# A change to a kernel

A Trainium2 kernel in Tile for eight cores. Each change is traced through the code before it is run; then its result is given, and at the end why.

## The reference

~~~python
import jax, jax.numpy as jnp
from jax import lax
import numpy as np
D_MODEL = 1024
BATCH = 1
SEQ = 512
DEPTH = 1
HEAD_DIM = 64
FOX_HEADS = 8
SWA_Q_HEADS = 8
SWA_KV_HEADS = 2
SWA_GROUP = SWA_Q_HEADS // SWA_KV_HEADS
WINDOW = 128
Q_BLOCK = 128
D_FF = 2816
ROPE_THETA = 10000.0
RMS_EPS = 1e-6
FOX_WIDTH = FOX_HEADS * HEAD_DIM
SWA_Q_WIDTH = SWA_Q_HEADS * HEAD_DIM
SWA_KV_WIDTH = SWA_KV_HEADS * HEAD_DIM
IN_SPLIT_SIZES = (FOX_WIDTH, FOX_WIDTH, FOX_WIDTH, FOX_HEADS, SWA_Q_WIDTH, SWA_KV_WIDTH, SWA_KV_WIDTH, D_MODEL, D_MODEL)
IN_COLS = sum(IN_SPLIT_SIZES)
kernel_name = "hybrid_fox_swa_sink_macaron"
def rms_norm(x, g):
    xf = x.astype(jnp.float32)
    y = xf * lax.rsqrt(jnp.mean(xf * xf, axis=-1, keepdims=True) + RMS_EPS) * g.astype(jnp.float32)
    return y.astype(x.dtype)
def swiglu(h, w_gate, w_up, w_down):
    return (jax.nn.silu(h @ w_gate) * (h @ w_up)) @ w_down
def rope_tables(seq_len, dtype):
    inv_freq = 1.0 / (ROPE_THETA ** (jnp.arange(0, HEAD_DIM, 2, dtype=jnp.float32) / HEAD_DIM))
    ang = jnp.arange(seq_len, dtype=jnp.float32)[:, None] * inv_freq[None, :]
    return jnp.cos(ang).astype(dtype), jnp.sin(ang).astype(dtype)
def apply_rope(x, cos, sin):
    x1, x2 = jnp.split(x, 2, axis=-1)
    c = cos[None, :, None, :]
    s = sin[None, :, None, :]
    return jnp.concatenate([x1 * c - x2 * s, x2 * c + x1 * s], axis=-1)
def fox_attention(q, k, v, log_f):
    B, S, H, dh = q.shape
    nb = S // Q_BLOCK
    scale = dh ** -0.5
    cum = jnp.cumsum(log_f, axis=1).transpose(0, 2, 1)
    qb = q.reshape(B, nb, Q_BLOCK, H, dh).transpose(1, 0, 2, 3, 4)
    cb = cum.reshape(B, H, nb, Q_BLOCK).transpose(2, 0, 1, 3)
    key_pos = jnp.arange(S)
    def block(args):
        i, q_i, c_i = args
        s = jnp.einsum('bqhd,bkhd->bhqk', q_i, k).astype(jnp.float32) * scale
        s = s + (c_i[..., :, None] - cum[:, :, None, :])
        q_pos = i * Q_BLOCK + jnp.arange(Q_BLOCK)
        causal = key_pos[None, :] <= q_pos[:, None]
        s = jnp.where(causal, s, -jnp.inf)
        p = jax.nn.softmax(s, axis=-1).astype(v.dtype)
        return jnp.einsum('bhqk,bkhd->bqhd', p, v)
    out = lax.map(block, (jnp.arange(nb), qb, cb))
    return out.transpose(1, 0, 2, 3, 4).reshape(B, S, H * dh)
def swa_sink_attention(q, k, v, sinks):
    B, S, Hq, dh = q.shape
    nb = S // WINDOW
    scale = dh ** -0.5
    qb = q.reshape(B, nb, WINDOW, SWA_KV_HEADS, SWA_GROUP, dh)
    def band(t):
        tb = t.reshape(B, nb, WINDOW, SWA_KV_HEADS, dh)
        prev = jnp.pad(tb, ((0, 0), (1, 0), (0, 0), (0, 0), (0, 0)))[:, :-1]
        return jnp.concatenate([prev, tb], axis=2)
    kb, vb = band(k), band(v)
    s = jnp.einsum('bnqhgd,bnkhd->bnhgqk', qb, kb).astype(jnp.float32) * scale
    q_off = jnp.arange(WINDOW)[:, None] + WINDOW
    k_off = jnp.arange(2 * WINDOW)[None, :]
    diff = q_off - k_off
    in_window = (diff >= 0) & (diff < WINDOW)
    exists = (jnp.arange(nb)[:, None] * WINDOW + k_off - WINDOW) >= 0
    mask = in_window[None] & exists[:, None, :]
    s = jnp.where(mask[None, :, None, None], s, -jnp.inf)
    sink = jnp.broadcast_to(sinks.astype(jnp.float32).reshape(1, 1, SWA_KV_HEADS, SWA_GROUP, 1, 1), s.shape[:-1] + (1,))
    p = jax.nn.softmax(jnp.concatenate([s, sink], axis=-1), axis=-1)[..., :-1].astype(v.dtype)
    out = jnp.einsum('bnhgqk,bnkhd->bnqhgd', p, vb)
    return out.reshape(B, S, Hq * dh)
def hybrid_mixer(h, w_in, forget_bias, sinks, w_branch_fox, w_branch_swa, w_out, cos, sin):
    B, S, _ = h.shape
    proj = h @ w_in
    cuts = [int(c) for c in np.cumsum(IN_SPLIT_SIZES)[:-1]]
    q_a, k_a, v_a, f_a, q_b, k_b, v_b, gate_a, gate_b = jnp.split(proj, cuts, axis=-1)
    log_f = jax.nn.log_sigmoid(f_a.astype(jnp.float32) + forget_bias.astype(jnp.float32))
    o_a = fox_attention(q_a.reshape(B, S, FOX_HEADS, HEAD_DIM), k_a.reshape(B, S, FOX_HEADS, HEAD_DIM),
                        v_a.reshape(B, S, FOX_HEADS, HEAD_DIM), log_f)
    qr = apply_rope(q_b.reshape(B, S, SWA_Q_HEADS, HEAD_DIM), cos, sin)
    kr = apply_rope(k_b.reshape(B, S, SWA_KV_HEADS, HEAD_DIM), cos, sin)
    o_b = swa_sink_attention(qr, kr, v_b.reshape(B, S, SWA_KV_HEADS, HEAD_DIM), sinks)
    merged = jax.nn.sigmoid(gate_a) * (o_a @ w_branch_fox) + jax.nn.sigmoid(gate_b) * (o_b @ w_branch_swa)
    return merged @ w_out
def setup_float32(seed: int = 0) -> dict:
    key = jax.random.key(0)
    ks = jax.random.split(key, 20)
    f32 = jnp.float32
    def dense(k, fan_in, fan_out):
        return jax.random.normal(k, (DEPTH, fan_in, fan_out), f32) * fan_in ** -0.5
    def gain(k):
        return 1.0 + 0.05 * jax.random.normal(k, (DEPTH, D_MODEL), f32)
    return {
        "x": jax.random.normal(ks[0], (BATCH, SEQ, D_MODEL), f32),
        "ffn1_pre_g": gain(ks[1]),
        "ffn1_post_g": gain(ks[2]),
        "ffn1_w_gate": dense(ks[3], D_MODEL, D_FF),
        "ffn1_w_up": dense(ks[4], D_MODEL, D_FF),
        "ffn1_w_down": dense(ks[5], D_FF, D_MODEL),
        "mix_pre_g": gain(ks[6]),
        "mix_post_g": gain(ks[7]),
        "w_in": dense(ks[8], D_MODEL, IN_COLS),
        "fox_forget_bias": 1.0 + 3.0 * jax.random.uniform(ks[9], (DEPTH, FOX_HEADS), f32),
        "swa_sinks": 0.5 * jax.random.normal(ks[10], (DEPTH, SWA_Q_HEADS), f32),
        "w_branch_fox": dense(ks[11], FOX_WIDTH, D_MODEL),
        "w_branch_swa": dense(ks[12], SWA_Q_WIDTH, D_MODEL),
        "w_out": dense(ks[13], D_MODEL, D_MODEL),
        "ffn2_pre_g": gain(ks[14]),
        "ffn2_post_g": gain(ks[15]),
        "ffn2_w_gate": dense(ks[16], D_MODEL, D_FF),
        "ffn2_w_up": dense(ks[17], D_MODEL, D_FF),
        "ffn2_w_down": dense(ks[18], D_FF, D_MODEL),
    }
def reference_float32(x, ffn1_pre_g, ffn1_post_g, ffn1_w_gate, ffn1_w_up, ffn1_w_down,
              mix_pre_g, mix_post_g, w_in, fox_forget_bias, swa_sinks,
              w_branch_fox, w_branch_swa, w_out,
              ffn2_pre_g, ffn2_post_g, ffn2_w_gate, ffn2_w_up, ffn2_w_down):
    S = x.shape[1]
    cos, sin = rope_tables(S, x.dtype)
    for l in range(DEPTH):
        h = swiglu(rms_norm(x, ffn1_pre_g[l]), ffn1_w_gate[l], ffn1_w_up[l], ffn1_w_down[l])
        x = x + 0.5 * rms_norm(h, ffn1_post_g[l])
        h = hybrid_mixer(rms_norm(x, mix_pre_g[l]), w_in[l], fox_forget_bias[l], swa_sinks[l],
                         w_branch_fox[l], w_branch_swa[l], w_out[l], cos, sin)
        x = x + rms_norm(h, mix_post_g[l])
        h = swiglu(rms_norm(x, ffn2_pre_g[l]), ffn2_w_gate[l], ffn2_w_up[l], ffn2_w_down[l])
        x = x + 0.5 * rms_norm(h, ffn2_post_g[l])
    return x
_drawn_inputs = setup_float32
def setup_float32(seed=0):
    import zlib
    import numpy as np
    out = dict(_drawn_inputs(seed))
    spreads = {}
    factors = {'swa_sinks': 8.0, 'ffn2_post_g': 3.62}
    for name, (base, spread) in spreads.items():
        noise = np.random.default_rng([zlib.crc32(name.encode()), seed]).standard_normal(out[name].shape)
        drawn = base * np.exp(spread * noise) if base else spread * noise
        out[name] = __import__('jax').numpy.asarray(drawn.astype(out[name].dtype))
    for name, factor in factors.items():
        out[name] = (out[name] * factor).astype(out[name].dtype)
    return out
def setup_inputs():
    return {k: jnp.asarray(v).astype(jnp.bfloat16) for k, v in setup_float32(0).items()}
def reference(**inputs):
    out = reference_float32(**{k: v.astype(jnp.float32) for k, v in inputs.items()})
    return jax.tree.map(lambda v: v.astype(jnp.bfloat16), out)
~~~

## The kernel

This version passes the check below. Parts that the changes do not touch are left out, as marked.

~~~python
import numpy as np
from concourse import bass, mybir
ACT = mybir.ActivationFunctionType
ALU = mybir.AluOpType
AX = mybir.AxisListType
BF = mybir.dt.bfloat16
F32 = mybir.dt.float32
CORES = ("core_a", "core_b", "hbm")
P = 128
D, KT = 1024, 8
NQ, T, TO = 4, 128, 16
FF, FP = 352, 384
EPS = 1e-6
def input_shard_spec():
    spec = {}
    for n in ("ffn1", "ffn2"):
        spec[n + "_w_gate"] = (None, None, CORES)
        spec[n + "_w_up"] = (None, None, CORES)
        spec[n + "_w_down"] = (None, CORES, None)
    spec["w_branch_fox"] = (None, None, CORES)
    spec["w_branch_swa"] = (None, None, CORES)
    spec["w_out"] = (None, CORES, None)
# ... lines 23 to 30 left out
class Streams:
    def __init__(self):
        self.live, self.free, self.done, self.n = [], {}, {}, 0
        self.queue, self.held = [], False
        self.slots = {"mm": [0.0] * 4, "sc": [0.0] * 2, "tr": [0.0], "st": [0.0]}
# ... lines 36 to 44 left out
    def spawn(self, gen, t=0.0):
        self.live.append([t, self.n, gen])
        self.n += 1
    def run(self):
        parked = []
        while self.live or parked or self.queue:
            self.live.sort(key=lambda s: (s[0], s[1]))
            if self.queue and not self.held:
                pe = self.free.get("PE", 0.0)
                best = min(self.queue, key=lambda e: (max(pe, e[0][0]), e[1]))
                at = max(pe, best[0][0])
                if not self.live or at <= self.live[0][0]:
                    self.queue.remove(best)
                    best[0][0] = at
                    self.live.insert(0, best[0])
                    self.held = True
            if not self.live:
                raise RuntimeError("streams wait for events nobody sets: %s" % [p[1] for p in parked])
# ... lines 63 to 69 left out
            if kind == "at":
                cur[0] = max(cur[0], what[1])
            elif kind == "spawn":
                self.spawn(what[1], cur[0])
            elif kind == "get":
# ... lines 75 to 77 left out
            elif kind == "put":
# ... lines 79 to 85 left out
            elif kind == "set":
# ... lines 87 to 91 left out
            elif kind == "wait":
# ... lines 93 to 97 left out
            else:
                start = max(cur[0], self.free.get(kind, 0.0))
                self.free[kind] = start + what[1]
                cur[0] = start + what[1] + what[2]
def V(n, c=1.04):
    return ("DVE", 70 + n * c, 170.0)
def A(n):
    return ("ACT", 75 + n * 0.833, 200.0)
def G(n):
    return ("POOL", n, 100.0)
def M(n, cols=T, lat=200.0):
    return ("PE", n * max(29.0, cols / 1.95 + 2.5), lat)
def NET(kb):
    return ("NET", kb * 22.7, 650.0)
def kernel(tc, ins, outs):
    nc = tc.nc
    out = outs[0]
    rope_d = nc.inline_tensor(rope_const())
    E = mybir.EngineType
    with (
        tc.sbuf_pool(name="persist", bufs=1) as per,
        tc.sbuf_pool(name="work", bufs=4) as wk,
        tc.psum_pool(name="ps", bufs=1) as ps,
    ):
        def mm_ps(shape):
            return ps.tile(shape, F32, name="mm", tag="mm", bufs=4)
        def sc_ps(shape, dt=F32):
            return ps.tile(shape, dt, name="sc", tag="sc", bufs=2)
        def tr_ps(shape, dt=BF):
            return ps.tile(shape, dt, name="tr", tag="tr", bufs=1)
        def st_ps(shape, dt=F32):
            return ps.tile(shape, dt, name="st", tag="st", bufs=1)
        Q = range(NQ)
        snd_rs = [per.tile([P, 8, P], BF, name=f"srs{q}") for q in Q]
        rcv_rs = [[per.tile([P, 8, P], BF, name=f"rrs{l}{q}") for q in Q] for l in range(3)]
        snd_ag = [[per.tile([P, P], BF, name=f"sag{l}{q}") for q in Q] for l in range(4)]
        rcv_ag = [[per.tile([P, 8, P], BF, name=f"rag{l}{q}") for q in Q] for l in range(4)]
        snd_o = [per.tile([P, P], BF, name=f"so{q}") for q in Q]
        rcv_o = [per.tile([P, 8, P], BF, name=f"ro{q}") for q in Q]
        shared = [t[:] for l in rcv_rs + rcv_ag for t in l] + [t[:] for t in rcv_o]
        gu = [[per.tile([P, KT, FP], BF, name=f"gu{l}{j}") for j in range(2)] for l in range(2)]
        wd = [per.tile([P, 3, D], BF, name=f"wd{l}") for l in range(2)]
        wp = per.tile([P, KT, 4, P], BF, name="wp")
        wv = per.tile([P, KT, 129], BF, name="wv")
        wb = per.tile([P, 8, P], BF, name="wb")
        wo = per.tile([P, D], BF, name="wo")
# ... lines 144 to 149 stand in the diff
        eps = per.tile([P, 1], F32, name="eps")
        ident = per.tile([P, P], BF, name="ident")
        swap = per.tile([P, P], BF, name="swap")
        ones = per.tile([P, P], BF, name="ones")
        maskc = per.tile([P, P], BF, name="maskc")
        maskpc = per.tile([P, 2 * P], F32, name="maskpc")
        tri = per.tile([P, P], F32, name="tri")
        qf = per.tile([P, 512], BF, name="qf")
        kf = per.tile([P, 512], BF, name="kf")
        qs = per.tile([P, 512], BF, name="qs")
        ks = per.tile([P, 512], BF, name="ks")
        vsb = per.tile([P, 4, P], BF, name="vsb")
        C = per.tile([P, 512], F32, name="C")
        nsk = per.tile([P, 2], F32, name="nsk")
        fbf = per.tile([P, 1], F32, name="fbf")
        gsig = [per.tile([P, 2, T], F32, name=f"gsig{q}") for q in Q]
        xres = [per.tile([P, P], F32, name=f"xres{q}") for q in Q]
        def load_gu(l, eng):
            n = ("ffn1", "ffn2")[l]
            for j, w in enumerate(("_w_gate", "_w_up")):
                for kk in (0, 4):
                    eng.dma_start(
                        out=gu[l][j][:, kk : kk + 4, 0:FF],
                        in_=ins[n + w][0].rearrange("(k p) f -> p k f", p=P)[:, kk : kk + 4, :],
                    )
        def load_wd(l, eng):
# ... lines 176 to 214 stand in the diff
            )
        nc.vector.memset(ident[:], 0.0)
        tri_fill(ident[:], ALU.not_equal, 1.0)
        nc.vector.memset(eps[:], EPS)
        nc.vector.memset(ones[:], 1.0 / D)
        for j in range(2):
            nc.vector.memset(gu[0][j][:, :, FF:FP], 0.0)
        nc.vector.memset(wd[0][96:128, 2, :], 0.0)
        nc.vector.memset(maskc[:], 0.0)
        tri_fill(maskc[:], ALU.is_ge, -1e38)
        nc.vector.memset(maskpc[:], 0.0)
        tri_fill(maskpc[:, 0:P], ALU.is_gt, -1e38, sign=-1)
        tri_fill(maskpc[:, P : 2 * P], ALU.is_ge, -1e38)
        nc.vector.memset(tri[:], -1.0)
        tri_fill(tri[:], ALU.is_ge, 0.0, sign=-1)
        for j in range(2):
            nc.gpsimd.memset(gu[1][j][:, :, FF:FP], 0.0)
        nc.gpsimd.memset(wd[1][96:128, 2, :], 0.0)
        for t in (qf, kf, qs, ks):
            nc.gpsimd.memset(t[64:128, :], 0.0)
        for b in (0, 64):
            nc.gpsimd.tensor_copy(swap[:, b : b + 32], ident[:, b + 32 : b + 64])
# ... lines 237 to 243 stand in the diff
            def a2a(dst, src):
                s = next(sems)
                inc = cc.remote_dma_broadcast_einops(
                    dst[:], src[:], remote_sem=s, rearrange="R p S f -> S p R f"
                )
                cc.wait_inc(s, inc, acquire=[dst[:]])
            def allgather(dst, src):
                s = next(sems)
                inc = cc.remote_dma_broadcast_einops(dst[:], src, remote_sem=s, repeat="R p f -> S p R f")
                cc.wait_inc(s, inc, acquire=[dst[:]])
            def gain(i):
                return gT[:, 8 * i : 8 * i + 8].unsqueeze(2).broadcast_to([P, 8, TO])
            def v3(ap):
# ... lines 257 to 284 stand in the diff
                yield M(1, 48)
                nc.vector.tensor_copy(gT[:, 8:48], g[:, 8:48])
                yield V(40)
                yield ("put", "st")
                for i in (1, 5):
# ... lines 290 to 296 stand in the diff
                yield G(500)
            def agr(l, q):
                ag = rcv_ag[l][q]
# ... lines 300 to 306 stand in the diff
                            pt[:, j, :], gu[l][w][:, k, P * j : P * j + P], rhs(k), start=k == 0, stop=k == KT - 1
                        )
                        if k in (3, 7):
                            yield M(4, lat=0.0)
                return pt
            def ffn(l, q, prio, src, post, nxt):
                tag = f"{l}{q}"
                yield ("wait", f"ag{src}{q}")
                yield ("get", "mm")
                yield ("lock", (prio, q))
# ... lines 317 to 329 stand in the diff
                    yield ("get", "mm")
                    pd = mm_ps([P, 2, T])
                    for e in range(2):
                        m = 2 * i + e
                        for j in range(3):
                            nc.tensor.matmul(
                                pd[:, e, :], wd[l][:, j, m * P : (m + 1) * P], hT[:, j, :], start=j == 0, stop=j == 2
                            )
                    yield M(6, lat=0.0)
# ... lines 339 to 350 stand in the diff
                    nc.scalar.activation(s[:], i[:], f, bias=b, scale=sc)
                    yield A(3 * T)
# ... lines 353 to 359 stand in the diff
                nc.vector.tensor_tensor(hT[:], cs[0][:], pu[:], ALU.mult)
# ... lines 361 to 366 stand in the diff
                yield ("PE", 0.0, 200.0)
                if i % 2:
                    nc.vector.tensor_copy(o, a)
                    yield V(2 * T)
                else:
                    nc.scalar.activation(o, a, ACT.Copy)
                    yield A(2 * T)
                yield ("put", "mm")
                yield ("set", ev)
            def rstd(src, name):
                sq = wk.tile([P, P], BF, name="sq", bufs=4)
                nc.scalar.activation(sq[:], src, ACT.Square)
                yield A(P)
                yield ("get", "st")
                st = st_ps([P, TO])
                for m in range(8):
                    nc.tensor.matmul(st[:], ones[:], sq[:, m * TO : (m + 1) * TO], start=m == 0, stop=m == 7)
                yield M(8, 32)
                r = wk.tile([P, TO], F32, name=name, bufs=4)
                nc.scalar.activation(r[:], st[:], ACT.Ln, bias=eps[:])
                yield A(TO)
                yield ("put", "st")
                nc.scalar.activation(r[:], r[:], ACT.Exp, scale=-0.5)
                yield A(TO)
                return r
            def prenorm(l, q, pre, ev):
                xg = wk.tile([P, P], F32, name="xg")
                nc.vector.tensor_tensor(v3(xg[:]), v3(xres[q][:]), gain(pre), ALU.mult)
                yield ("DVE", 203.0, 0.0)
                r = yield from rstd(xres[q][:], "r2")
                nc.vector.tensor_tensor(v3(snd_ag[l][q][:]), v3(xg[:]), bc(r[:]), ALU.mult)
                yield V(P)
                allgather(rcv_ag[l][q], snd_ag[l][q][:])
                yield NET(32)
                yield ("set", ev)
            def exchange(l, q, rs, post, nxt):
                for i in range(4):
                    yield ("wait", f"{rs}{i}")
# ... lines 405 to 407 left out
                a4 = wk.tile([P, 4, P], BF, name="a4", bufs=3)
                a2 = wk.tile([P, 2, P], BF, name="a2")
                hs = wk.tile([P, P], F32, name="hs")
                hg = wk.tile([P, P], F32, name="hg")
                nc.vector.tensor_tensor(a4[:], r[:, 0:4, :], r[:, 4:8, :], ALU.add)
                yield V(512, 0.52)
                nc.vector.tensor_tensor(a2[:], a4[:, 0:2, :], a4[:, 2:4, :], ALU.add)
                yield V(256, 0.52)
                nc.vector.tensor_tensor(hs[:], a2[:, 0, :], a2[:, 1, :], ALU.add)
                yield V(P)
                nc.vector.tensor_tensor(v3(hg[:]), v3(hs[:]), gain(post), ALU.mult)
                yield ("DVE", 203.0, 0.0)
                r1 = yield from rstd(hs[:], "r1")
                nc.vector.tensor_tensor(v3(hg[:]), v3(hg[:]), bc(r1[:]), ALU.mult)
                yield V(P)
                if nxt is None:
                    yield from final(q, hg)
                    return
                nc.vector.tensor_tensor(xres[q][:], xres[q][:], hg[:], ALU.add)
                yield V(P)
                yield from prenorm(nxt, q, 2 * nxt, f"ag{nxt}{q}")
            def final(q, hg):
                nc.vector.tensor_tensor(snd_ag[3][q][:], xres[q][:], hg[:], ALU.add)
                yield V(P)
                rcv = rcv_ag[3][q]
                allgather(rcv, snd_ag[3][q][:])
# ... lines 434 to 440 stand in the diff
                yield ("DVE", 400.0, 200.0)
# ... lines 442 to 448 stand in the diff
                yield V(512)
                yield ("put", "tr")
                nc.sync.dma_start(out=out[0, T * q : T * q + T, :], in_=ob[:])
# ... lines 452 to 458 stand in the diff
                yield ("DVE", 400.0, 0.0)
                def ptile(i, dst):
                    for k in range(KT):
                        nc.tensor.matmul(dst, wp[:, k, i, :], rhs(k), start=k == 0, stop=k == KT - 1)
                        if k in (3, 7):
                            yield M(4, lat=0.0)
                yield ("get", "mm", 2)
                yield ("get", "sc")
                yield ("lock", (2, q))
                p1 = mm_ps([P, T])
                yield from ptile(1, p1[:])
                yield ("spawn", rope_part(q, p1))
                p0 = mm_ps([P, T])
                yield from ptile(0, p0[:])
                yield ("spawn", qk_part(q, p0))
                pv = sc_ps([P, 129])
                for k in range(KT):
                    nc.tensor.matmul(pv[:], agk[:, k, :], wv[:, k, :], start=k == 0, stop=k == KT - 1)
                    if k in (3, 7):
                        yield M(4, 129, lat=0.0)
                yield ("spawn", v_part(q, pv))
                yield ("unlock",)
                yield ("spawn", attn(q))
                yield ("get", "mm")
                yield ("lock", (2.5, q))
                pg = mm_ps([P, 2, T])
                for i in range(2):
                    yield from ptile(2 + i, pg[:, i, :])
                yield ("unlock",)
                yield ("spawn", gate_part(q, pg))
                yield ("wait", f"ago{q}")
                yield ("get", "mm", 2)
                yield ("lock", (3, q))
                ro = rcv_o[q]
                pa, pb = mm_ps([P, T]), mm_ps([P, T])
                for r in range(8):
                    nc.tensor.matmul(pa[:], wb[0:64, r, :], ro[0:64, r, :], start=r == 0, stop=r == 7)
                    nc.tensor.matmul(pb[:], wb[64:128, r, :], ro[64:128, r, :], start=r == 0, stop=r == 7)
                yield M(9)
# ... lines 498 to 504 stand in the diff
                yield V(T)
                yield ("put", "mm", 2)
                nc.vector.tensor_tensor(mg[:], ma[:], mb[:], ALU.add)
                yield V(T)
                yield ("lock", (3, q))
                for i in range(4):
                    yield ("get", "mm")
                    pt = mm_ps([P, 2, T])
                    for e in range(2):
                        m = 2 * i + e
                        nc.tensor.matmul(pt[:, e, :], wo[:, m * P : (m + 1) * P], mg[:], start=True, stop=True)
                    yield M(2, lat=0.0)
                    yield ("spawn", scatter(i, pt, q, f"rsm{q}{i}"))
                yield ("unlock",)
                yield ("spawn", exchange(1, q, f"rsm{q}", 3, 2))
            def qk_part(q, p0):
                cs = slice(T * q, T * q + T)
                yield ("PE", 0.0, 200.0)
                nc.scalar.activation(qf[0:64, cs], p0[0:64, :], ACT.Copy, scale=0.125)
                yield A(T)
                nc.scalar.activation(kf[0:64, cs], p0[64:128, :], ACT.Copy)
                yield A(T)
                yield ("put", "mm")
                yield ("set", f"qk{q}")
# ... lines 529 to 535 stand in the diff
                nc.vector.tensor_tensor(rc[:], p1[:], rope[:, 0, cs], ALU.mult)
                yield V(T)
                yield ("put", "mm")
                yield ("get", "sc")
                pr = sc_ps([P, T])
                nc.tensor.matmul(pr[:], swap[:], qk[:], start=True, stop=True)
                yield M(1)
                rs = wk.tile([P, T], F32, name="rs", bufs=2)
                nc.vector.tensor_tensor(rs[:], pr[:], rope[:, 1, cs], ALU.mult)
                yield V(T)
                yield ("put", "sc")
                nc.gpsimd.tensor_tensor(rc[:], rc[:], rs[:], ALU.add)
                yield G(430)
                nc.gpsimd.tensor_scalar(qs[0:64, cs], rc[0:64, :], 0.125, None, ALU.mult)
                yield G(300)
                nc.gpsimd.tensor_copy(ks[0:64, cs], rc[64:128, :])
                yield G(300)
                yield ("set", f"rope{q}")
            def v_part(q, pv):
                cs = slice(T * q, T * q + T)
                yield ("PE", 0.0, 200.0)
                z = wk.tile([P, 1], F32, name="z")
                e = wk.tile([P, 1], F32, name="e")
                lf = wk.tile([P, 1], F32, name="lf")
                nc.scalar.activation(e[:], pv[:, 128:129], ACT.Abs, bias=fbf[:])
                yield A(2)
                nc.vector.tensor_scalar(z[:], pv[:, 128:129], fbf[:], 0.0, ALU.add, ALU.min)
                nc.scalar.activation(e[:], e[:], ACT.Exp, scale=-1.0)
                yield A(2)
                nc.scalar.activation(e[:], e[:], ACT.Ln, bias=1.0)
                yield A(2)
                nc.scalar.activation(vsb[:, q, :], pv[:, 0:128], ACT.Copy)
                yield ("ACT", 190.0, 0.0)
                yield ("put", "sc")
                lb = wk.tile([P, P], F32, name="lb", bufs=2)
                nc.vector.tensor_tensor(lf[:], z[:], e[:], ALU.subtract)
                yield V(2)
                nc.vector.tensor_copy(lb[:], lf[:].broadcast_to([P, P]))
                yield V(128)
                yield ("get", "sc")
                cps = sc_ps([P, T])
                nc.tensor.matmul(cps[:], lb[:], tri[:], start=True, stop=True)
                yield M(4)
                if q == 0:
                    nc.vector.tensor_copy(C[:, cs], cps[:])
                else:
                    nc.vector.tensor_scalar(C[:, cs], cps[:], C[:, T * q - 1 : T * q], None, ALU.add)
# ... lines 583 to 588 stand in the diff
                nc.vector.tensor_scalar(g[:], pg[:], -40.0, None, ALU.max)
                yield V(2 * T)
                yield ("put", "mm")
                for f, b, s in ((ACT.Exp, 0.0, -1.0), (ACT.Ln, 1.0, 1.0), (ACT.Exp, 0.0, -1.0)):
                    nc.scalar.activation(g[:], g[:], f, bias=b, scale=s)
                    yield A(2 * T)
            def attn(q):
                for w in (f"qk{q}", f"rope{q}", f"C{q}"):
                    yield ("wait", w)
                qc = slice(P * q, P * q + P)
                nk = P * (q + 1)
                n2 = P if q == 0 else 2 * P
                nb = n2 // P
                k0 = nk - n2
                yield ("get", "sc", 2)
                sf = sc_ps([P, 512])
                nc.tensor.matmul(sf[:, 0:nk], qf[:, qc], kf[:, 0:nk], start=True, stop=False)
                nc.tensor.matmul(sf[:, nk - P : nk], ident[:], maskc[:], start=False, stop=True)
                yield M(1, nk + P, 0.0)
                ssw = sc_ps([P, 2 * P])
                nc.tensor.matmul(ssw[:, 0:n2], qs[:, qc], ks[:, k0:nk], start=True, stop=True)
                yield M(1, n2)
                st = wk.tile([P, 8], F32, name="stt", bufs=4)
                s2 = wk.tile([P, 512], F32, name="s2", bufs=2)
                nc.vector.tensor_tensor_reduce(
                    s2[:, 0:nk], sf[:, 0:nk], C[:, 0:nk], -1.0, 3e38, ALU.add, ALU.min, st[:, 0:1]
                )
                yield V(nk)
                yield ("put", "sc")
                pf = wk.tile([P, 512], BF, name="pf", bufs=2)
                nc.scalar.activation(
                    pf[:, 0:nk], s2[:, 0:nk], ACT.Exp, scale=-1.0, bias=st[:, 0:1], accum_out=st[:, 1:2]
                )
                s3 = wk.tile([P, 2 * P], F32, name="s3", bufs=2)
                nc.vector.tensor_tensor_reduce(
                    s3[:, 0:n2], ssw[:, 0:n2], maskpc[:, 2 * P - n2 :], -1.0, nsk[:, 0:1], ALU.add, ALU.min, st[:, 2:3]
                )
                yield V(n2)
                yield ("put", "sc")
                psw = wk.tile([P, 2 * P], BF, name="psw", bufs=3)
                nc.scalar.activation(
                    psw[:, 0:n2], s3[:, 0:n2], ACT.Exp, scale=-1.0, bias=st[:, 2:3], accum_out=st[:, 3:4]
                )
                yield A(nk)
                yield A(n2)
                nc.scalar.activation(st[:, 4:5], nsk[:, 1:2], ACT.Exp, bias=st[:, 2:3])
                yield A(1)
                yield ("get", "tr")
                tp = tr_ps([P, 768])
                for b in range(q + 1):
                    nc.tensor.transpose(tp[:, b * P : b * P + P], pf[:, b * P : b * P + P], ident[:])
                for b in range(nb):
                    nc.tensor.transpose(tp[:, nk + b * P : nk + b * P + P], psw[:, b * P : b * P + P], ident[:])
                yield M(q + 1 + nb, P)
                pT = wk.tile([P, 768], BF, name="pT", bufs=2)
                nc.vector.tensor_copy(pT[:, 0 : nk + n2], tp[:, 0 : nk + n2])
                yield V(nk + n2, 0.52)
                yield ("put", "tr")
                nc.vector.tensor_scalar(st[:, 3:4], st[:, 3:4], st[:, 4:5], None, ALU.add)
                nc.vector.reciprocal(st[:, 5:6], st[:, 1:2])
                nc.vector.reciprocal(st[:, 6:7], st[:, 3:4])
                yield ("get", "sc")
                po = sc_ps([P, P])
                for b in range(q + 1):
                    nc.tensor.matmul(
                        po[:, 0:64], pT[:, b * P : b * P + P], vsb[:, b, 0:64], start=b == 0, stop=b == q
                    )
                for b in range(nb):
                    nc.tensor.matmul(
                        po[:, 64:128],
                        pT[:, nk + b * P : nk + b * P + P],
                        vsb[:, q + 1 - nb + b, 64:128],
                        start=b == 0,
                        stop=b == nb - 1,
# ... lines 663 to 669 stand in the diff
                yield ("put", "sc")
                yield ("get", "tr")
                ot = tr_ps([P, P])
                nc.tensor.transpose(ot[:], ob[:], ident[:])
                yield M(1, P)
                nc.scalar.activation(snd_o[q][:], ot[:], ACT.Copy)
                yield A(P)
                yield ("put", "tr")
# ... lines 678 to 683 stand in the diff
                S.spawn(mixer(q))
                S.spawn(ffn(1, q, 4, 2, 5, None))
            S.spawn(gains_late())
            S.run()
~~~

## The check

Each version is built for the chip and then run in the instruction-level simulator with its race detector on. The run must end, and the outputs must be finite and agree with the reference within bounds. A version can fail by a data race, a semaphore race, a deadlock, NaN or inf, wrong values, a read of memory that it has not written, or a refusal by the build. The simulator fills memory that was never written with NaN and refuses most reads of bytes that still belong to an earlier tile. Tile gives a tile its slot at its first write; tiles of one tag take their slots in the order in which the code first writes them, while other ready work may be reordered; a deadlock over slots is found when the kernel is built.

## Change 1, to the kernel above

~~~diff
--- before.py
+++ after.py
@@ -144,6 +144,9 @@
         rope = per.tile([P, 2, 512], F32, name="rope")
         gsm = per.tile([48, P], BF, name="gsm")
         gT = per.tile([P, 48], F32, name="gT")
+        x0 = wk.tile([P, D], BF, name="x0", tag="agk", bufs=3)
+        xg0 = wk.tile([P, KT, T], BF, name="xg0", tag="agk", bufs=3)
+        R0 = per.tile([P, T], F32, name="R0")
         xo = [per.tile([32, D], BF, name=f"xo{i}") for i in range(2)]
         fb = per.tile([P, 1], BF, name="fb")
         sk = per.tile([P, 1], BF, name="sk")
@@ -176,39 +179,68 @@
             w = ins[("ffn1", "ffn2")[l] + "_w_down"][0]
             eng.dma_start(out=wd[l][:, 0:2, :], in_=w[0:256, :].rearrange("(k p) f -> p k f", p=P))
             eng.dma_start(out=wd[l][0:96, 2, :], in_=w[256:352, :])
+        own = (1, 2, 3, 0)
+        nc.sync.dma_start(out=x0[:], in_=ins["x"][0, 0:T, :])
+        gains = ("ffn1_pre_g", "ffn1_post_g", "mix_pre_g", "mix_post_g", "ffn2_pre_g", "ffn2_post_g")
+        def load_gain(i, eng):
+            eng.dma_start(out=gsm[8 * i : 8 * i + 8, :], in_=ins[gains[i]][0].rearrange("(k p) -> k p", p=P))
+        load_gain(0, nc.scalar)
         apid = nc.scalar.partition_id()
-        for q in Q:
+        for i, q in enumerate(own):
             nc.scalar.dma_start(
-                out=xo[q // 2][TO * (q % 2) : TO * (q % 2) + TO, :], in_=ins["x"][0, bass.ds(apid * TO + T * q, TO), :]
-            )
-        gains = ("ffn1_pre_g", "ffn1_post_g", "mix_pre_g", "mix_post_g", "ffn2_pre_g", "ffn2_post_g")
-        for i, g in enumerate(gains):
-            (nc.sync if i < 1 else nc.gpsimd).dma_start(
-                out=gsm[8 * i : 8 * i + 8, :], in_=ins[g][0].rearrange("(k p) -> k p", p=P)
+                out=xo[i // 2][TO * (i % 2) : TO * (i % 2) + TO, :], in_=ins["x"][0, bass.ds(apid * TO + T * q, TO), :]
             )
         nc.scalar.preload_act_table_set("natural_log_exp_and_others")
         load_gu(0, nc.sync)
         load_wd(0, nc.sync)
+        for i in range(1, 6):
+            load_gain(i, nc.sync)
         pid = nc.sync.partition_id()
         win = ins["w_in"][0].rearrange("(k p) c -> p k c", p=P)
         grp = pid // 4
-        nc.sync.dma_start(out=wp[:, :, 1, 0:64], in_=win[:, :, bass.ds(pid * 64 + 1544, 64)])
-        nc.sync.dma_start(out=wp[:, :, 1, 64:128], in_=win[:, :, bass.ds(grp * 64 + 2056, 64)])
-        nc.sync.dma_start(out=wp[:, :, 0, 0:64], in_=win[:, :, bass.ds(pid * 64, 64)])
-        nc.sync.dma_start(out=wp[:, :, 0, 64:128], in_=win[:, :, bass.ds(pid * 64 + 512, 64)])
-        nc.sync.dma_start(out=wv[:, :, 0:64], in_=win[:, :, bass.ds(pid * 64 + 1024, 64)])
-        nc.sync.dma_start(out=wv[:, :, 64:128], in_=win[:, :, bass.ds(grp * 64 + 2184, 64)])
-        nc.sync.dma_start(out=wv[:, :, 128:129], in_=win[:, :, bass.ds(pid + 1536, 1)])
-        nc.sync.dma_start(out=fb[:], in_=ins["fox_forget_bias"][0:1, bass.ds(pid, 1)].broadcast_to([P, 1]))
-        nc.sync.dma_start(out=sk[:], in_=ins["swa_sinks"][0:1, bass.ds(pid, 1)].broadcast_to([P, 1]))
-        nc.sync.dma_start(out=rope[:], in_=rope_d[:])
-        nc.sync.dma_start(out=wp[:, :, 2, :], in_=win[:, :, bass.ds(pid * 128 + 2312, 128)])
-        nc.sync.dma_start(out=wp[:, :, 3, :], in_=win[:, :, bass.ds(pid * 128 + 3336, 128)])
-        nc.sync.dma_start(out=wb[0:64, :, :], in_=ins["w_branch_fox"][0].rearrange("(r p) c -> p r c", p=64))
-        nc.sync.dma_start(out=wb[64:128, :, :], in_=ins["w_branch_swa"][0].rearrange("(r p) c -> p r c", p=64))
-        nc.sync.dma_start(out=wo[:], in_=ins["w_out"][0])
-        load_gu(1, nc.sync)
-        load_wd(1, nc.sync)
+        def win_load(dst, start, n):
+            return lambda: nc.sync.dma_start(out=dst, in_=win[:, :, bass.ds(start, n)])
+        def gu_load(l, j, kk):
+            w = ins[("ffn1", "ffn2")[l] + ("_w_gate", "_w_up")[j]][0].rearrange("(k p) f -> p k f", p=P)
+            return lambda: nc.sync.dma_start(out=gu[l][j][:, kk : kk + 4, 0:FF], in_=w[:, kk : kk + 4, :])
+        def wb_load(b, name):
+            return lambda: nc.sync.dma_start(
+                out=wb[b : b + 64, :, :], in_=ins[name][0].rearrange("(r p) c -> p r c", p=64)
+            )
+        def one_load(dst, src):
+            return lambda: nc.sync.dma_start(out=dst, in_=src)
+        groups = {
+            "hT00": (
+                wp[0:1, 0, 1, 0:1],
+                win_load(wp[:, :, 1, 0:64], pid * 64 + 1544, 64),
+                win_load(wp[:, :, 1, 64:128], grp * 64 + 2056, 64),
+                one_load(rope[:], rope_d[:]),
+            ),
+            "hT01": (
+                wp[0:1, 0, 0, 0:1],
+                win_load(wp[:, :, 0, 0:64], pid * 64, 64),
+                win_load(wp[:, :, 0, 64:128], pid * 64 + 512, 64),
+                win_load(wv[:, :, 0:64], pid * 64 + 1024, 64),
+                win_load(wv[:, :, 64:128], grp * 64 + 2184, 64),
+                win_load(wv[:, :, 128:129], pid + 1536, 1),
+                one_load(fb[:], ins["fox_forget_bias"][0:1, bass.ds(pid, 1)].broadcast_to([P, 1])),
+                one_load(sk[:], ins["swa_sinks"][0:1, bass.ds(pid, 1)].broadcast_to([P, 1])),
+            ),
+            "hT02": (
+                wp[0:1, 0, 2, 0:1],
+                win_load(wp[:, :, 2, :], pid * 128 + 2312, 128),
+                win_load(wp[:, :, 3, :], pid * 128 + 3336, 128),
+            ),
+            "hT03": (
+                wb[0:1, 0, 0:1],
+                wb_load(0, "w_branch_fox"),
+                wb_load(64, "w_branch_swa"),
+                one_load(wo[:], ins["w_out"][0]),
+            ),
+            "C0": (gu[1][0][0:1, 0, 0:1], gu_load(1, 0, 0), gu_load(1, 0, 4)),
+            "C1": (gu[1][1][0:1, 0, 0:1], gu_load(1, 1, 0), gu_load(1, 1, 4)),
+            "C2": (wd[1][0:1, 0, 0:1], lambda: load_wd(1, nc.sync)),
+        }
         def tri_fill(t, keep_op, fill, base=0, sign=1):
             nc.gpsimd.affine_select(
                 out=t, in_=t, pattern=[[-sign, P]], compare_op=keep_op, fill=fill, base=base, channel_multiplier=sign
@@ -237,7 +269,7 @@
             nc.gpsimd.tensor_copy(swap[:, b + 32 : b + 64], ident[:, b : b + 32])
         with (
             tc.collective(replica_groups=[list(range(8))], shared_outs=shared, sems=32) as cc,
-            tc.manual_schedule(engines={E.PE, E.DVE, E.Activation, E.Pool}),
+            tc.manual_schedule(engines={E.PE, E.DVE, E.Activation, E.Pool, E.SP}),
         ):
             sems = iter(cc.sems)
             S = Streams()
@@ -257,28 +289,62 @@
                 return ap.rearrange("p (m t) -> p m t", t=TO)
             def bc(r):
                 return r.unsqueeze(1).broadcast_to([P, 8, TO])
-            def start():
+            def let_go(ev, src):
+                dst, *loads = groups[ev]
+                nc.gpsimd.tensor_copy(dst, src)
+                for load in loads:
+                    load()
+            def start0():
                 yield ("at", 2700.0)
                 yield ("get", "st")
                 yield ("get", "tr")
                 g = st_ps([P, 8], BF)
                 nc.tensor.transpose(g[:], gsm[0:8, :], ident[0:8, 0:8])
-                yield M(1, 8)
                 nc.vector.tensor_copy(gT[:, 0:8], g[:])
-                yield V(8)
+                tp = tr_ps([P, KT, T])
+                for k in range(KT):
+                    nc.tensor.transpose(tp[:, k, :], x0[:, k * P : (k + 1) * P], ident[:])
+                    if k % 4 == 3:
+                        yield M(4, 220)
+                        h = slice(k - 3, k + 1)
+                        gb = gT[:, h].unsqueeze(2).broadcast_to([P, 4, T])
+                        nc.vector.tensor_tensor(xg0[:, h, :], tp[:, h, :], gb, ALU.mult)
+                        yield ("DVE", 600.0, 0.0)
                 yield ("put", "st")
+                yield ("set", "ag00")
+                sq = wk.tile([P, KT, T], BF, name="agk", tag="agk", bufs=3)
+                yield ("at", 5300.0)
+                for k in (0, 4):
+                    nc.scalar.activation(sq[:, k : k + 4, :], tp[:, k : k + 4, :], ACT.Square)
+                    yield A(512)
+                yield ("put", "tr")
+                yield ("get", "st")
+                st = st_ps([P, T])
+                for k in range(KT):
+                    nc.tensor.matmul(st[:], ones[:], sq[:, k, :], start=k == 0, stop=k == 7)
+                yield M(8)
+                nc.scalar.activation(R0[:], st[:], ACT.Ln, bias=eps[:])
+                yield A(T)
+                yield ("put", "st")
+                nc.scalar.activation(R0[:], R0[:], ACT.Exp, scale=-0.5)
+                yield A(T)
+            def start():
+                yield ("at", 5000.0)
+                yield ("get", "tr")
                 for i in range(2):
                     tp = tr_ps([P, KT, 32])
                     for k in range(KT):
                         nc.tensor.transpose(tp[:, k, :], xo[i][:, k * P : (k + 1) * P], ident[0:32, 0:32])
                     yield M(8, 64)
-                    for q in (2 * i, 2 * i + 1):
-                        nc.vector.tensor_copy(v3(xres[q][:]), tp[:, :, TO * (q % 2) : TO * (q % 2) + TO])
+                    for j in range(2):
+                        q = own[2 * i + j]
+                        nc.vector.tensor_copy(v3(xres[q][:]), tp[:, :, TO * j : TO * j + TO])
                         yield V(P)
-                        yield ("spawn", prenorm(0, q, 0, f"ag0{q}"))
+                        if q:
+                            yield ("spawn", prenorm(0, q, 0, f"ag0{q}"))
                 yield ("put", "tr")
             def gains_late():
-                yield ("at", 13000.0)
+                yield ("at", 11500.0)
                 yield ("get", "st")
                 g = st_ps([P, 48], BF)
                 nc.tensor.transpose(g[:], gsm[:], ident[0:48, 0:48])
@@ -290,7 +356,7 @@
                     c = gT[:, 8 * i : 8 * i + 8]
                     nc.vector.tensor_scalar(c, c, 0.5, None, ALU.mult)
                     yield V(8)
-                yield ("at", 16000.0)
+                yield ("wait", "hT02")
                 nc.gpsimd.tensor_scalar(nsk[:, 0:1], sk[:], -1.0, None, ALU.mult)
                 nc.gpsimd.tensor_copy(nsk[:, 1:2], sk[:])
                 nc.gpsimd.tensor_copy(fbf[:], fb[:])
@@ -300,7 +366,7 @@
                 return lambda k: ag[:, :, k * TO : (k + 1) * TO]
             def tiles3(l, w, q, src):
                 pt = mm_ps([P, 3, T])
-                rhs = agr(src, q)
+                rhs = agr(src, q) if (l, q) != (0, 0) else lambda k: xg0[:, k, :]
                 for j in range(3):
                     for k in range(KT):
                         nc.tensor.matmul(
@@ -317,13 +383,13 @@
                 pg = yield from tiles3(l, 0, q, src)
                 yield ("unlock",)
                 cs = []
-                yield ("spawn", silu_part(pg, cs))
+                yield ("spawn", silu_part(pg, cs, (l, q) == (0, 0)))
                 yield ("get", "mm")
                 yield ("lock", (prio, q))
                 pu = yield from tiles3(l, 1, q, src)
                 yield ("unlock",)
                 hT = wk.tile([P, 3, T], BF, name="hT", bufs=3)
-                yield ("spawn", up_part(pu, cs, hT, "hT" + tag))
+                yield ("spawn", up_part(pu, cs, hT, "hT" + tag, (l, q) == (0, 0)))
                 yield ("wait", "hT" + tag)
                 yield ("lock", (prio, q))
                 for i in range(4):
@@ -339,12 +405,16 @@
                     yield ("spawn", scatter(i, pd, q, f"rs{l}{q}{i}"))
                 yield ("unlock",)
                 yield ("spawn", exchange(2 * l, q, f"rs{l}{q}", post, nxt))
-            def silu_part(pg, cs):
+            R0b = R0[:].unsqueeze(1).broadcast_to([P, 3, T])
+            def silu_part(pg, cs, scale):
                 c = wk.tile([P, 3, T], F32, name="c", bufs=3)
                 s = wk.tile([P, 3, T], F32, name="s", bufs=3)
                 cs += [c, s]
                 yield ("PE", 0.0, 200.0)
-                nc.vector.tensor_scalar(c[:], pg[:], -40.0, None, ALU.max)
+                if scale:
+                    nc.vector.tensor_tensor(c[:], pg[:], R0b, ALU.mult)
+                    yield V(3 * T)
+                nc.vector.tensor_scalar(c[:], c[:] if scale else pg[:], -40.0, None, ALU.max)
                 yield V(3 * T)
                 yield ("put", "mm")
                 for i, f, b, sc in ((c, ACT.Exp, 0.0, -1.0), (s, ACT.Ln, 1.0, 1.0), (s, ACT.Exp, 0.0, -1.0)):
@@ -353,7 +423,13 @@
                 nc.gpsimd.tensor_tensor(c[:], c[:], s[:], ALU.mult)
                 yield G(1100)
                 cs.append(1)
-            def up_part(pu, cs, hT, ev):
+            def up_part(pu, cs, hT, ev, scale):
+                if scale:
+                    us = wk.tile([P, 3, T], F32, name="us", bufs=1)
+                    yield ("PE", 0.0, 200.0)
+                    nc.vector.tensor_tensor(us[:], pu[:], R0b, ALU.mult)
+                    yield V(3 * T)
+                    pu = us
                 while len(cs) < 3:
                     yield ("PE", 0.0, 100.0)
                 yield ("PE", 0.0, 200.0)
@@ -361,6 +437,8 @@
                 yield V(3 * T)
                 yield ("put", "mm")
                 yield ("set", ev)
+                if ev in groups:
+                    let_go(ev, hT[0:1, 0, 0:1])
             def scatter(i, pt, q, ev):
                 o = snd_rs[q][:, :, 2 * TO * i : 2 * TO * (i + 1)].rearrange("p s (m t) -> p s m t", t=TO)
                 a = pt[:].rearrange("p m (s t) -> p s m t", t=TO)
@@ -434,7 +512,7 @@
                 yield NET(32)
                 yield ("get", "tr")
                 tp = tr_ps([P, D])
-                rk = wk.tile([P, 8, T], BF, name="agk", bufs=2)
+                rk = wk.tile([P, 8, T], BF, name="agk", tag="agk", bufs=3)
                 nc.vector.tensor_copy(
                     rk[:].rearrange("p k (r t) -> p r k t", t=TO), rcv[:].rearrange("p r (k t) -> p r k t", t=TO)
                 )
@@ -442,7 +520,7 @@
                 for m in range(8):
                     nc.tensor.transpose(tp[:, m * P : (m + 1) * P], rk[:, m, :], ident[:])
                 yield M(8)
-                ob = wk.tile([P, D], BF, name="ot", bufs=2)
+                ob = wk.tile([P, D], BF, name="ot", tag="agk", bufs=3)
                 nc.vector.tensor_copy(ob[:, 0:512], tp[:, 0:512])
                 yield V(512)
                 nc.vector.tensor_copy(ob[:, 512:], tp[:, 512:])
@@ -452,7 +530,7 @@
             def mixer(q):
                 yield ("wait", f"ag1{q}")
                 ag, rhs = rcv_ag[1][q], agr(1, q)
-                agk = wk.tile([P, KT, T], BF, name="agk", bufs=2)
+                agk = wk.tile([P, KT, T], BF, name="agk", tag="agk", bufs=3)
                 nc.vector.tensor_copy(
                     agk[:].rearrange("p k (r t) -> p r k t", t=TO), ag[:].rearrange("p r (k t) -> p r k t", t=TO)
                 )
@@ -498,7 +576,7 @@
                 yield ("unlock",)
                 ma = wk.tile([P, T], F32, name="ma", bufs=2)
                 mb = wk.tile([P, T], F32, name="mb", bufs=2)
-                mg = wk.tile([P, T], BF, name="mg")
+                mg = wk.tile([P, T], BF, name="mg", bufs=2)
                 nc.vector.tensor_tensor(ma[:], pa[:], gsig[q][:, 0, :], ALU.mult)
                 yield ("DVE", 203.0, 0.0)
                 nc.vector.tensor_tensor(mb[:], pb[:], gsig[q][:, 1, :], ALU.mult)
@@ -529,7 +607,7 @@
             def rope_part(q, p1):
                 cs = slice(T * q, T * q + T)
                 yield ("PE", 0.0, 200.0)
-                qk = wk.tile([P, T], BF, name="qk")
+                qk = wk.tile([P, T], BF, name="qk", bufs=2)
                 nc.scalar.activation(qk[:], p1[:], ACT.Copy)
                 yield A(T)
                 rc = wk.tile([P, T], F32, name="rc", bufs=2)
@@ -583,6 +661,8 @@
                 yield V(T)
                 yield ("put", "sc")
                 yield ("set", f"C{q}")
+                if f"C{q}" in groups:
+                    let_go(f"C{q}", C[0:1, T * q : T * q + 1])
             def gate_part(q, pg):
                 g = gsig[q]
                 yield ("PE", 0.0, 200.0)
@@ -663,7 +743,7 @@
                     )
                 yield ("DVE", 300.0, 0.0)
                 yield M(q + 1 + nb, 64)
-                ob = wk.tile([P, P], BF, name="ob")
+                ob = wk.tile([P, P], BF, name="ob", bufs=2)
                 nc.vector.tensor_scalar(ob[:, 0:64], po[:, 0:64], st[:, 5:6], None, ALU.mult)
                 nc.vector.tensor_scalar(ob[:, 64:128], po[:, 64:128], st[:, 6:7], None, ALU.mult)
                 yield V(200)
@@ -678,6 +758,7 @@
                 allgather(rcv_o[q], snd_o[q][:])
                 yield NET(32)
                 yield ("set", f"ago{q}")
+            S.spawn(start0())
             S.spawn(start())
             for q in Q:
                 S.spawn(ffn(0, q, 1, 0, 1, 1))
~~~

### Trace

1. Hunks in order.
 - Tiles: `x0`, `xg0` (tag `agk`, 3 slots) and `R0` ([P,128] F32) appear.
 - Loads: `x0` and gain 0 go first; `xo` rows are permuted by `own`; the later weight loads become lambdas in `groups`.
 - Schedule: `E.SP` joins `manual_schedule`.
 - Streams: `let_go` and `start0` are added; `start` begins at 5000 and skips the prenorm of q=0; `gains_late` moves to 11500 and waits for `hT02`.
 - FFN (0,0): `tiles3` reads `xg0`; `silu_part` and `up_part` multiply by `R0b`; `up_part` and `C{q}` call `let_go`.
 - Tags and bufs: `rk`, `ob`, `agk`, `sq` share `agk`; `mg`, `qk`, attention's `ob` drop to 2.

2. Tag `agk`. First writes in order: `x0` (DMA), `xg0` (first DVE multiply), `sq` (first Square). These fill three slots of 2 KiB; every shape in the tag is 1024 bf16, or 2 KiB. The fourth, the first mixer's `agk`, takes `x0`'s slot, whose last readers are start0's transposes. A later one takes `xg0`'s slot, last read by the up matmuls of ffn(0,0). Both are long before the mixer, which needs `ag1{q}`. No cycle.

3. PSUM in start0. `tp` is [128,8,128] bf16, 2 KiB, one bank; `st` is [128,128] F32, 512 B. The transposes write bf16 from bf16 input, which the PSUM page allows. `g` is a bf16 tile of `st`, copied to `gT` before `put st`. DVE takes one PSUM input (`tp`) and one SBUF input (`gb`): legal. Slot `st` is put after the second multiply and got again for the sum. That balances.

4. x rows. `own=(1,2,3,0)`: i=0 puts tokens of q=1 in `xo[0][0:16]`, i=3 puts q=0 in `xo[1][16:32]`. `start` uses `q = own[2*i+j]` and columns `TO*j`, so i=1, j=1 gives q=0. This agrees. `if q` skips only q=0, whose `ag00` start0 sets.

5. `let_go`. The Pool copy writes one element of the destination, for example `wp[0:1,0,1,0:1]`, from `hT[0:1,0,0:1]`; the first load covers that element. The DMA therefore follows the copy by a write-after-write, and the real data overwrite the dummy. `hT` is SBUF, so Pool may read it. For `C0` the source is `C`, also SBUF F32. It closes. The sk and fb loads sit in `hT01`, and `gains_late` waits for `hT02`; tiles q=1 start first by `own` at the same prio, so the order looks right, though it rests on event times.

6. Scaling algebra. The gate should be silu((W·xg)·r) and up (W·xg)·r. `xg0` carries the gain without r, so `R0` must be 1/rms per token, broadcast over partitions by `ones` = 1/D. Ln then Exp with scale -0.5 in place gives it. Correct only if each multiply is placed after the Exp.

7. Who orders the multiply after the Exp? `start0` ends with the Exp and sets no event after it; `ag00` is set before Square. `silu_part` has only `yield ("PE", 0.0, 200.0)` before `nc.vector.tensor_tensor(c[:], pg[:], R0b, ALU.mult)`. No `wait` names R0. Order of tracing is thus set by the stream clock, which can be computed from the printed `else` branch: start = max(cur, free), cur = start + cost + latency.

8. start0's clock. At 2700, M(4,220) is 4×115.3 = 461, so cur = 3361; DVE 600 with no latency gives 3961. The second half: PE 3961 to 4423, cur 4623, DVE to 5223. `ag00` is set at 5223. `at` 5300. A(512) = 501.5 + 200: cur 6001.5, then 6703. `put tr`, `get st`, emit the eight `ones` matmuls at 6703.

9. ffn(0,0)'s clock. Its lock is taken at 5223. Each M(4) is 272.6 with no latency; six of them make 1635, so PE is free at 6858. The sixth is charged at 6585, before start0 arrives at 6703. So start0's M(8) = 545 runs 6858 to 7403, cur 7603. At 7603 it emits Ln; A(128) = 182 + 200 gives cur 7984. Only then is the Exp emitted.

10. silu_part's clock. It is spawned at 6858. Other PE work charged by then: `start`, freed by `put tr` at 6703, charges M(8,64) = 283, so PE is free at 7685. `silu_part` yields the zero-cost PE entry: start 7685, cur 7885. At 7885 it emits the multiply by `R0b`, 99 ns before the Exp at 7984.

11. Could hidden lines alter this order? The get/put bodies are left out. If `start` charges PE before start0, the Exp moves to about 8267 and silu stays at 7885. If `start` charges after silu, silu comes at 7603 and the Exp stays at 7984. No other stream has PE work near: `gains_late` is at 11500, and the prenorms follow `start`'s copies. ffn's next lock cannot precede silu, since `at` = 7685 exceeds the live head 6858. So every variant places the multiply before the Exp. At 7885 the Ln, emitted at 7603, comes first; only in the variants with start first or with a tie might the multiply precede the Ln too.

12. What is then read? Under the manual schedule the streams' emission order is the program order, and Tile tracks dependences by that order: the multiply reads Ln's output, and the Exp waits as a write-after-read. So there is no race and no deadlock. The value is ln(mean square + eps), about ±0.04 for x near unit variance, where about 1 is wanted. In the printed order R0 is written, so it is not NaN.

13. `up_part`: its matmuls run from 7685 to about 9600, then its multiply reads R0 after the Exp at 7984. That one is right.

14. Effect. The gate is scaled by a small number of random sign, so silu gives about half of it: h is roughly ±0.02·g·u instead of silu(g)·u. The post norm rescales the size, but the sign and shape of h are wrong for tokens 0 to 127, in about half of them with flipped sign. That enters x with weight 0.5 and passes through attention to later tokens. The outputs stay finite.

15. Remaining: `us` with one buffer is used once; `put mm` follows its read of `pu`. The bufs cut to 2 hold short-lived tiles and Tile adds the waits. These close.

16. Forecast: the unwaited read of `R0` in `silu_part` is met on every run with the same order, giving finite wrong values. A variant in which the multiply precedes the Ln would be an unwritten read, which ranks second. The other places close.

Verdict before the run: it gives wrong values (chance of passing: 14 in 100).

### Result

The version gave wrong values.

~~~text
AssertionError: relative error 4.358606e-01 > 2e-2
assert 0.43586064685793985 < 0.02
~~~

## Trying a fix

Steps 7 to 12 found it: silu_part's multiply by `R0b` is emitted near 7885, before the Exp near 7984. It therefore takes the logarithm for tokens 0 to 127, which fits the finite 0.4359 against the bound 2e-2. An event after the Exp must gate both readers.

~~~diff
--- before.py
+++ after.py
@@ -329,4 +329,5 @@
                 nc.scalar.activation(R0[:], R0[:], ACT.Exp, scale=-0.5)
                 yield A(T)
+                yield ("set", "R0")
             def start():
                 yield ("at", 5000.0)
@@ -413,4 +414,5 @@
                 yield ("PE", 0.0, 200.0)
                 if scale:
+                    yield ("wait", "R0")
                     nc.vector.tensor_tensor(c[:], pg[:], R0b, ALU.mult)
                     yield V(3 * T)
@@ -428,4 +430,5 @@
                     us = wk.tile([P, 3, T], F32, name="us", bufs=1)
                     yield ("PE", 0.0, 200.0)
+                    yield ("wait", "R0")
                     nc.vector.tensor_tensor(us[:], pu[:], R0b, ALU.mult)
                     yield V(3 * T)
~~~

Both multiplies are now emitted after the Exp, so Tile makes them wait for 1/rms. `start0` needs no `mm` slot after `ag00`, so a parked `silu_part`, which holds one and no lock, cannot stall it. No tile or semaphore is added. The model clock of ffn(0,0) shifts by about 480 ns, which may reorder later streams; a second fault that the wrong gate hid is the remaining risk, and a small one. Chance of passing: 88 in 100.

The patched version passed the check.

The run confirms the event after the Exp as the cure; the patched version was not run on a chip. It gives up a little emission freedom: the gate multiply now follows the Exp. "An event after the Exp must gate both readers" is too strong: step 13 already places `up_part`'s multiply after the Exp, so its wait only makes that order explicit, and no run tested it alone.

## Why change 1 failed

Tile takes the dependences of a tile's accesses in the order in which the code issues them, and here `Streams` sets that order. A reader issued between two writes of `R0` thus gets the first write's value, without a race. Before the change the factor was made and used in one stream: `prenorm` took `r` from `yield from rstd(...)` and only then multiplied. A chip would be harmed too: the program itself multiplies by the logarithm (not run).

The trace in hindsight. The forecast was right. Step 7 found the missing wait; steps 8 to 10 decided it, and recounted, 461, 5223, 6703, 6858, 7603 and 7685 all hold. Step 11 rested on left-out get and put bodies and on the order in which `start` and `start0` are charged. Its doubt whether the multiply might precede the Ln is answered by the result: the check fails a read of unwritten memory under a name of its own, and the version failed by wrong values. Step 13 holds as well. Step 5's order of `hT01` before `hT02` rests on event times still, and the patched version passes with it.

To carry over. When a change moves a factor out of a producer stream and applies it in another stream of a manually scheduled kernel, check that the consumer is always issued after the factor's last in-place write; a wait for an event set after that write makes it certain. An order left to estimated clock times can place the read between two writes.
